# A change to a kernel

A Trainium2 kernel in Tile for eight cores. Each change is traced through the code before it is run; then its result is given, and at the end why.

## The inputs

From the reference program:

~~~python
D_MODEL = 1024
BATCH = 1
SEQ = 2048
DEPTH = 1
CHUNK = 64
EPS = 1e-6
NEG = -1e30
A_HEADS = 8
A_KV_HEADS = 2
A_HEAD_DIM = 64
A_WINDOW = 128
A_WIN_CHUNKS = A_WINDOW // CHUNK
B_HEADS = 8
B_HEAD_DIM = 64
B_KV_RANK = 128
IDX_HEADS = 8
IDX_DIM = 64
TOPK_MAX = 256
Q_BLOCK = 128
REL_BUCKETS = 32
REL_MAX_DIST = 128
N_BIAS_HEADS = A_HEADS + B_HEADS
D_FF = ((-(-8 * D_MODEL // 3)) + 255) // 256 * 256
A_Q_W = A_HEADS * A_HEAD_DIM
A_KV_W = A_KV_HEADS * A_HEAD_DIM
B_Q_W = B_HEADS * B_HEAD_DIM
IDX_Q_W = IDX_HEADS * IDX_DIM
SPLITS = [A_Q_W, A_KV_W, A_KV_W, B_Q_W, B_KV_RANK, IDX_Q_W, IDX_DIM, IDX_HEADS, D_MODEL, D_MODEL]
D_IN = sum(SPLITS)
kernel_name = "hybrid_swa_sink_dsa_gated_trunk"
_drawn_inputs = setup_float32
def setup_float32(seed: int = 0) -> dict:
    key = jax.random.key(0)
    ks = jax.random.split(key, 20)
    f32 = jnp.float32
    def nrm(k, shape, scale):
        return jax.random.normal(k, shape, f32) * scale
    def gain(k, shape):
        return 1.0 + 0.02 * jax.random.normal(k, shape, f32)
    return {
        "x": jax.random.normal(ks[0], (BATCH, SEQ, D_MODEL), f32),
        "norm1_g": gain(ks[1], (DEPTH, D_MODEL)),
        "w_in": nrm(ks[2], (DEPTH, D_MODEL, D_IN), D_MODEL ** -0.5),
        "rel_bias": nrm(ks[3], (REL_BUCKETS, N_BIAS_HEADS), 0.5),
        "sinks": nrm(ks[4], (DEPTH, A_HEADS), 0.5),
        "kv_norm_g": gain(ks[5], (DEPTH, B_KV_RANK)),
        "w_uk": nrm(ks[6], (DEPTH, B_KV_RANK, B_HEAD_DIM), B_KV_RANK ** -0.5),
        "w_uv": nrm(ks[7], (DEPTH, B_KV_RANK, B_HEAD_DIM), B_KV_RANK ** -0.5),
        "w_branch_a": nrm(ks[8], (DEPTH, A_Q_W, D_MODEL), A_Q_W ** -0.5),
        "w_branch_b": nrm(ks[9], (DEPTH, B_Q_W, D_MODEL), B_Q_W ** -0.5),
        "w_out": nrm(ks[10], (DEPTH, D_MODEL, D_MODEL), D_MODEL ** -0.5),
        "norm2_g": gain(ks[11], (DEPTH, D_MODEL)),
        "w_ffn_gate": nrm(ks[12], (DEPTH, D_MODEL, D_FF), D_MODEL ** -0.5),
        "w_ffn_up": nrm(ks[13], (DEPTH, D_MODEL, D_FF), D_MODEL ** -0.5),
        "w_ffn_down": nrm(ks[14], (DEPTH, D_FF, D_MODEL), D_FF ** -0.5),
        "norm_f_g": gain(ks[15], (D_MODEL,)),
    }
def setup_float32(seed=0):
    import zlib
    import numpy as np
    out = dict(_drawn_inputs(seed))
    spreads = {}
    factors = {'norm1_g': 5.125, 'sinks': 8.0, 'kv_norm_g': 8.0, 'norm2_g': 3.851, 'norm_f_g': 2.862}
    for name, (base, spread) in spreads.items():
        noise = np.random.default_rng([zlib.crc32(name.encode()), seed]).standard_normal(out[name].shape)
        drawn = base * np.exp(spread * noise) if base else spread * noise
        out[name] = __import__('jax').numpy.asarray(drawn.astype(out[name].dtype))
    for name, factor in factors.items():
        out[name] = (out[name] * factor).astype(out[name].dtype)
    return out
def setup_inputs():
    return {k: jnp.asarray(v).astype(jnp.bfloat16) for k, v in setup_float32(0).items()}
~~~

## The kernel

This version passes the check below. Parts that the changes do not touch are left out, as marked.

~~~python
import concourse.bass as bass
from concourse import mybir
from concourse.masks import make_identity
from concourse.replica_groups import get_cc_xor_peer_info
F32 = mybir.dt.float32
BF = mybir.dt.bfloat16
FR = mybir.dt.float32r
AF = mybir.ActivationFunctionType
OP = mybir.AluOpType
AX = mybir.AxisListType.X
P = 128
D = 1024
KT = 8
DFF = 2816
NF = 22
EPS = 1e-6
NEG = -1e30
GROUPS = [list(range(8))]
SEGS = [(15, 0, 165), (14, 165, 192), (13, 192, 210), (12, 210, 224), (11, 224, 233), (10, 233, 240),
        (9, 240, 244), (8, 244, 248), (7, 248, 249), (6, 249, 250), (5, 250, 251), (4, 251, 252),
        (3, 252, 253), (2, 253, 254), (1, 254, 255), (0, 255, 256), (17, 256, 257), (18, 257, 258),
        (19, 258, 259), (20, 259, 260), (21, 260, 261), (22, 261, 262), (23, 262, 263), (24, 263, 267),
        (25, 267, 271), (26, 271, 278), (27, 278, 287), (28, 287, 301), (29, 301, 319), (30, 319, 346),
        (31, 346, 383)]
ROWW = 384
LAST = (0, 1, 6, 7, 2, 3, 4, 5)
BYDMA = 6
KF = 6
KA = 5
HAIR = 2.0 ** -20
DVE_COUNT = 11 * P
def input_shard_spec():
    return {}
def bcast_rows(ap1d, n=P):
    return ap1d.unsqueeze(0).partition_broadcast(n) if False else ap1d.unsqueeze(0).to_broadcast([n, ap1d.shape[0]])
class K:
    def __init__(self, tc, ins, outs):
        self.tc, self.nc, self.ins, self.outs = tc, tc.nc, ins, outs
        self.wdma = self.nc.sync
        self.pb, self.rb = 3, 2
    def rstd_of(self, sb, junk, src, n, name, behind=None):
        nc = self.nc
        ms = sb.tile([P, 1], F32, tag="sm_" + name + "a", bufs=2, name="ms")
        sq = nc.scalar.activation(junk, src, AF.Square, scale=float(n) ** -0.5, accum_out=ms[:])
        if behind:
            self.after(sq, behind)
        rs = sb.tile([P, 1], F32, tag="sm_" + name + "b", bufs=2, name="rs")
        nc.gpsimd.tensor_scalar(ms[:], ms[:], EPS, None, OP.add)
        self.rsop = nc.gpsimd.tensor_tensor(rs[:], ms[:], self.mhalf[:, 0:1], OP.pow).ins.name
        return rs
    def norm_h(self, sb, x, rs, hbf, hlo, c0):
        nc = self.nc
        h = sb.tile([P, D], F32, tag="r", bufs=self.rb, name="h")
        nc.vector.scalar_tensor_tensor(h[:], x, rs[:], self.g1b[:], OP.mult, OP.mult)
        self.to_cols(h[:], hbf, hlo, c0)
    def to_cols(self, h, hbf, hlo, c0):
        nc = self.nc
        for half in range(2):
            ps = self.ps.tile([P, 512], F32, tag="tp", bufs=2, name="pst")
# ... lines 60 to 62 left out
            v = ps[:].rearrange("p (k c) -> p k c", k=4)
            dst = hbf[:, half * 4:half * 4 + 4, c0:c0 + P]
            self.nop = nc.scalar.copy(dst, v).ins.name
            if hlo is None:
                continue
            nc.vector.tensor_tensor(hlo[:, half * 4:half * 4 + 4, c0:c0 + P], v, dst, OP.subtract)
    def krhs(self, kt, prow, b0, nb, hl=None):
        s0 = 15 - b0
        e = s0 - nb
        bs = slice(b0, b0 + nb) if b0 < 8 else slice(s0, e if e >= 0 else None, -1)
        cs = slice(0, P) if b0 < 8 else slice(P, 2 * P)
        return kt[prow, bs, cs] if hl is None else kt[prow, bs, hl, cs]
    def kblk(self, kt, prow, b):
        return kt[prow, b, 0:P] if b < 8 else kt[prow, 15 - b, P:2 * P]
    def vblk(self, b):
        return self.vg[:, b, 0:64] if b < 8 else self.vg[:, 15 - b, 64:128]
    def prologue(self):
        nc, tc, ins, per, ps = self.nc, self.tc, self.ins, self.per, self.ps
# ... lines 81 to 84 left out
        self.g1b = pro.tile([P, D], BF, name="g1b")
        nc.scalar.dma_start(out=self.g1b[:], in_=bcast_rows(ins["norm1_g"][0]))
        pid = nc.partition_id()
        self.pid = pid
        tab = pro.tile([16, 32], BF, name="tab")
        wI = pro.tile([P, KT, 720], BF, name="wI")
        kvg = pro.tile([P, 1], BF, name="kvg")
        wuk = pro.tile([P, 64], BF, name="wuk")
        wuv = pro.tile([P, 64], BF, name="wuv")
        xh = pro.tile([P, D], BF, name="xh")
        sk = pro.tile([P, 8], BF, name="sk")
        self.W = [per.tile([P, 4096], BF, name=f"W{i}") for i in range(4)]
        self.R = [per.tile([P, 4096], BF, name=f"R{i}") for i in range(3)]
        self.wi = 0
        self.xt = [per.tile([P, D], BF, name=f"x{t}") for t in range(2)]
        with tc.manual_schedule(engines={mybir.EngineType.SP}):
            for t in range(2):
                off = pid * P if t == 0 else (15 - pid) * P
                nc.sync.dma_start(out=self.xt[t][:], in_=ins["x"][0, bass.ds(off, P), :])
            nc.sync.dma_start(out=wI[:, 0:4, 8:720], in_=win[:, 0:4, 1280:1992])
            nc.sync.dma_start(out=wI[:, 4:8, 8:720], in_=win[:, 4:8, 1280:1992])
            nc.sync.dma_start(out=xh[0:64], in_=ins["x"][0, bass.ds(((pid * 2 + 31) & 31) * 64, 64), :])
            nc.sync.dma_start(out=xh[64:128], in_=ins["x"][0, bass.ds((15 - pid) * P - 64, 64), :])
            nc.sync.dma_start(out=kvg[:], in_=ins["kv_norm_g"][0].unsqueeze(1))
            nc.sync.dma_start(out=wuk[:], in_=ins["w_uk"][0])
            nc.sync.dma_start(out=wuv[:], in_=ins["w_uv"][0])
            with nc.allow_non_contiguous_dma("tiny table"):
                nc.sync.dma_start(out=tab[:], in_=ins["rel_bias"].rearrange("b h -> h b"))
            nc.sync.dma_start(out=sk[:], in_=bcast_rows(ins["sinks"][0]))
            self.wbq, self.waq, self.wkv = self.wcols(768, 512), self.wcols(0, 512), self.wcols(512, 256)
        self.g2b = per.tile([P, D], BF, name="g2b")
        self.gfb = per.tile([P, D], BF, name="gfb")
        self.kiT = per.tile([P, 8, 2, 256], BF, name="kiT")
        self.kbT = per.tile([P, 8, 256], FR, name="kbT")
        self.vg = per.tile([P, 8, P], BF, name="vg")
        pk1 = pro.tile([P, 2, 256], BF, name="pk1")
        pk2 = pro.tile([P, 256], FR, name="pk2")
        pv = pro.tile([P, P], BF, name="pv")
        self.mhalf = per.tile([P, 2], F32, name="mhalf")
        nc.vector.memset(self.mhalf[:], -0.5)
        warm = pro.tile([P, 1], F32, name="warm")
        with tc.high_priority():
            nc.scalar.activation(warm[:], self.mhalf[:, 0:1], AF.Square)
        self.idf = per.tile([P, P], F32, name="idf")
        self.idb = per.tile([P, P], BF, name="idb")
        self.accA = per.tile([P, 1024], F32, name="accA")
        self.accB = per.tile([P, 2048], F32, name="accB")
        hbf = per.tile([P, KT, 2 * P], BF, name="hbf")
        hlo = per.tile([P, KT, 2 * P], BF, name="hlo")
        self.hbf, self.hlo = hbf, hlo
        HL = (hbf, hlo)
        wukr = pro.tile([P, 2, 64], FR, name="wukr")
        wuvr = pro.tile([P, 64], FR, name="wuvr")
        kvgf = pro.tile([P, 1], F32, name="kvgf")
        latT = pro.tile([P, 256], FR, name="latT")
        self.hh = per.tile([P, KT, P], BF, name="hh")
        self.wq = per.tile([P, 16], F32, name="wq")
        self.it8 = per.tile([P, 8], F32, name="it8")
        self.sink = per.tile([P, 8], F32, name="sink")
        self.nsink = per.tile([P, 8], F32, name="nsink")
        self.lm = [per.tile([P, 2048], F32, name=f"lm{i}")[:] for i in range(2)]
        POOL = {mybir.EngineType.Pool}
        with tc.manual_schedule(engines=POOL):
            make_identity(nc, self.idf[:])
            nc.gpsimd.iota(self.accB[:], pattern=[[1, 2048]], base=0, channel_multiplier=0,
                           allow_small_or_imprecise_dtypes=True)
            nc.vector.tensor_copy(self.idb[:], self.idf[:])
            wu = ps.tile([P, 512], F32, tag="o", bufs=1, name="wu")
# ... lines 153 to 155 left out
            for i, x in enumerate(self.xt):
                junk = pro.tile([P, D], BF, tag="p", bufs=2, name="junk")
# ... lines 158 to 161 left out
            junk = pro.tile([P, D], BF, tag="p", bufs=2, name="junk")
            rss.append(self.rstd_of(pro, junk[:], xh[:], D, "n12", tdone))
            nc.gpsimd.tensor_copy(wI[:, :, 0:8], wI[:, :, 712:720])
            nc.gpsimd.tensor_scalar(self.accB[:], self.accB[:], -1e-33, 0.0, OP.mult, OP.add)
            nc.gpsimd.tensor_copy(self.accA[:], self.accB[:, :1024])
            nc.gpsimd.tensor_copy(kvgf[:], kvg[:])
            for c in range(2):
                nc.gpsimd.tensor_copy(wukr[:, c], wuk[:])
            nc.gpsimd.tensor_copy(wuvr[:], wuv[:])
            p1 = ps.tile([P, 512], F32, tag="ix", bufs=self.ixb, name="p1")
            i = 0
# ... lines 173 to 180 left out
            p2 = ps.tile([P, 2, 256], F32, tag="tp", bufs=2, name="p2")
# ... lines 182 to 188 left out
            with tc.collective(replica_groups=GROUPS, shared_outs=[self.kiT[:], self.kbT[:], self.vg[:]], sems=3) as cc:
                rv0, rv1, rv2 = cc.sems
                inc0 = cc.remote_dma_broadcast_einops(self.kiT[:], pk1[:], remote_sem=rv0, repeat="R p h f -> S p R h f")
                latn = pro.tile([P, 2, P], F32, name="latn")
                ms = pro.tile([P, 2], F32, name="msl")
                rs = pro.tile([P, 2], F32, name="rsl")
                for t in range(2):
                    junk = pro.tile([P, P], BF, tag="junk2", bufs=2, name="junk2")
                    nc.scalar.activation(junk[:], p2[:, t, 8:136], AF.Square, scale=128.0 ** -0.5, accum_out=ms[:, t:t + 1])
                nc.gpsimd.tensor_scalar(ms[:], ms[:], EPS, None, OP.add)
                nc.gpsimd.tensor_tensor(rs[:], ms[:], self.mhalf[:], OP.pow)
                for t in range(2):
                    nc.vector.tensor_scalar(latn[:, t], p2[:, t, 8:136], rs[:, t:t + 1], None, OP.mult)
                p3 = ps.tile([P, 512], F32, tag="tp", bufs=2, name="p3")
                for t in range(2):
# ... lines 204 to 206 left out
                p4 = ps.tile([P, 512], F32, tag="tp", bufs=2, name="p4")
                nc.tensor.matmul(p4[:, :256], wukr[:].rearrange("p a b -> p (a b)"), latT[:], start=True, stop=True)
                nc.scalar.copy(pk2[:], p4[:, :256])
                p5 = ps.tile([P, 512], F32, tag="tp", bufs=2, name="p5")
                for t in range(2):
                    nc.tensor.matmul(p5[:, t * 64:(t + 1) * 64], latT[:, t * P:(t + 1) * P], wuvr[:], start=True, stop=True)
                nc.vector.tensor_copy(pv[:], p5[:, :P])
                inc1 = cc.remote_dma_broadcast_einops(self.kbT[:], pk2[:], remote_sem=rv1, repeat="R p f -> S p R f")
                inc2 = cc.remote_dma_broadcast_einops(self.vg[:], pv[:], remote_sem=rv2, repeat="R p f -> S p R f")
                self.sent = cc.last_trigger.ins.name
                cc.wait_inc(rv0, inc0, acquire=[self.kiT[:]])
                cc.wait_inc(rv1, inc1, acquire=[self.kbT[:]])
                cc.wait_inc(rv2, inc2, acquire=[self.vg[:]])
            self.iqT = [per.tile([P, 2, 2, 256], BF, name=f"iqT{c2}") for c2 in range(2)]
            self.ri, self.pi, self.later = 0, 0, []
# ... lines 222 to 224 left out
            self.tg = per.tile([P, 16, 256], BF, name="tg")
            self.hx = self.tg[:].rearrange("p a b -> p (a b)").bitcast(F32)[:, 0:D]
            self.after(nc.vector.scalar_tensor_tensor(self.hx, xh[:], rss[2][:], self.g1b[:], OP.mult, OP.mult), kdone)
            self.M0 = per.tile([P, 1], F32, name="M0")
            nc.gpsimd.tensor_copy(self.sink[:], sk[:])
            nc.gpsimd.tensor_scalar(self.nsink[:], self.sink[:], -1.0, 0.0, OP.mult, OP.add)
            it8i = pro.tile([P, 8], mybir.dt.int32, name="it8i")
            nc.gpsimd.iota(it8i[:], pattern=[[1, 8]], base=0, channel_multiplier=0)
            nc.gpsimd.tensor_copy(self.it8[:], it8i[:])
            rowd = nc.dram_tensor("rowd", [2, 8, ROWW], BF)
            row = pro.tile([16, ROWW], F32, name="row")
            nc.gpsimd.memset(row[:, 383:384], 0.0)
            for b, s, e in SEGS:
                nc.gpsimd.tensor_copy(row[:, 383 - e:383 - s], tab[:, b:b + 1].to_broadcast([16, e - s]))
            rowa = pro.tile([16, ROWW], BF, name="rowa")
            nc.gpsimd.tensor_copy(rowa[:], row[:])
            c15 = pro.tile([16, 1], F32, name="c15")
            nc.gpsimd.tensor_copy(c15[:], tab[:, 15:16])
            rowb = pro.tile([16, ROWW], BF, name="rowb")
            nc.gpsimd.tensor_tensor(rowb[:], row[:], c15[:].to_broadcast([16, ROWW]), OP.subtract)
            nc.sync.dma_start(out=rowd[0], in_=rowa[0:8])
            nc.sync.dma_start(out=rowd[1], in_=rowb[8:16])
            self.row_ap = rowd[0, 0, 0:1]
        pro_cm.__exit__(None, None, None)
    def bias_tables(self, sb):
        nc = self.nc
        rvs = []
        for off, w in ((0, 192), (8 * ROWW, 256)):
            rv_ = sb.tile([P, 8, w], BF, name=f"rv{w}")
            nc.sync.dma_start(out=rv_[:], in_=bass.AP(self.row_ap.tensor, self.row_ap.offset + off,
                                                      [[1, P], [ROWW, 8], [1, w]]))
            rvs.append(rv_)
        nc.gpsimd.memset(rvs[0][0:64, :, 0:64], NEG)
        nc.gpsimd.memset(rvs[0][64:128, :, 128:192], NEG)
        self.biasA = rvs[0][:, :, ::-1]
        self.nbB = rvs[1][:, :, ::-1]
    def after(self, op, name):
        self.tc.add_manual_dep(op.ins, name,
                               mybir.DependencyInfo(mybir.DependencyClass.Sync, mybir.DependencyReason.DATA),
                               reason="order by hand")
    def after_send(self, load):
        self.after(load, self.sent)
    def iq_proj(self, w, c2):
        nc = self.nc
        for c in range(2):
            pq = self.ps.tile([P, 512], F32, tag="ix", bufs=self.ixb, name="pq")
            i = 0
            for H in (self.hbf, self.hlo):
                for k in range(KT):
                    nc.tensor.matmul(pq[:, :256], w[:, k, c * P:(c + 1) * P], H[:, k, :], start=i == 0, stop=i == 15)
                    i += 1
            nc.scalar.copy(self.iqT[c2][:, c, 0], pq[:, :256])
            nc.vector.tensor_tensor(self.iqT[c2][:, c, 1], pq[:, :256], self.iqT[c2][:, c, 0], OP.subtract)
    def wtile(self, parts):
        w = self.W[self.wi % len(self.W)]
        self.wi += 1
        for (view, src) in parts:
            self.wdma.dma_start(out=view(w), in_=src)
        return w
    def wcols(self, c0, n):
        w = self.wtile([(lambda w: w[:, :8 * n].rearrange("p (k c) -> p k c", k=8), self.win[:, :, c0:c0 + n])])
        return w[:, :8 * n].rearrange("p (k c) -> p k c", k=8)
    def wrows(self, src, k0, nk):
        v = src.rearrange("(k p) c -> p k c", p=P)
        w = self.wtile([(lambda w: w[:, :nk * 1024].rearrange("p (k c) -> p k c", k=nk), v[:, k0:k0 + nk, :])])
        return w[:, :nk * 1024].rearrange("p (k c) -> p k c", k=nk)
    def idx(self, t, b0, b1, hps=range(4), later=None):
        nc = self.nc
        acc = self.accA if t == 0 else self.accB
        for hp in hps:
            self.ri += 1
            r = self.lm[self.ri % 2].rearrange("p (e c) -> p e c", e=2)
            for g0 in range(b0, b1, 4):
# ... lines 298 to 301 left out
                px = [self.ps.tile([P, 512], F32, tag=tag, bufs=bufs, name="ix") for _ in range(2)]
                for i, (qh, kh) in enumerate(((0, 0), (0, 1), (1, 0))):
                    for e in range(2):
                        pr = slice(64 * e, 64 * e + 64)
                        nc.tensor.matmul(px[e][:, :w], self.iqT[hp // 2][pr, hp % 2, qh, t * P:(t + 1) * P],
                                         self.krhs(self.kiT, pr, g0, nb, kh), start=i == 0, stop=i == 2)
# ... lines 308 to 310 left out
            def add(hp=hp, r=r, cuts=((b0, bm), (bm, b1)) if b1 - b0 > 1 else ((b0, b1),)):
                for e in range(2):
                    h = hp * 2 + e
                    for c0, c1 in cuts:
                        a = acc[:, c0 * P:c1 * P]
                        nc.vector.scalar_tensor_tensor(a, r[:, e, (c0 - b0) * P:(c1 - b0) * P],
                                                       self.wq[:, t * 8 + h:t * 8 + h + 1], a, OP.mult, OP.add)
            if later is None:
                add()
            else:
                later.append(add)
    def topk(self, sb, tiles):
# ... lines 323 to 326 left out
        for t, bl, acc in tiles:
            n = (bl + 1) * P
            mb = (self.iqT[0][:].rearrange("p a b c -> p (a b c)")[:, :n] if t == 0 else
                  sb.tile([P, n], BF, tag=f"mb{t}", bufs=1, name="mb")[:])
# ... lines 331 to 337 left out
            else:
                jk, u = kb[:, 0:n], sb.tile([P, 2048], BF, tag="p", bufs=self.pb, name="u")[:, :n]
            S.append((t, n, acc, mb, jk, u))
        def s1(t, nm):
            return sb.tile([P, 1], F32, tag=f"k{t}{nm}", bufs=2, name=nm)
# ... lines 343 to 352 left out
        def bisect(lo0, width, iters, act):
# ... lines 354 to 384 left out
            return cand
        lo = bisect(-1.0, 2.0, 9, [t for t, *_ in S if t == 0 and len(S) > 1])
        for t, n, acc, mb, jk, u in S:
            rM2, nf = s1(t, "rM2"), s1(t, "nf")
# ... lines 389 to 401 left out
        for t, n, acc, mb, jk, u in S:
            z = self.lm[t][:, :n]
            v.scalar_tensor_tensor(z, jk, NEG, acc, OP.mult, OP.add)
            z8s[t] = sb.tile([P, 8], F32, tag="z8", bufs=2, name="z8")
            v.max(z8s[t][:], z)
        for t, n, acc, mb, jk, u in S:
# ... lines 408 to 410 left out
            oh = sb.tile([P, 8], F32, tag="oh", bufs=2, name="oh")
            v.tensor_scalar(oh[:], self.it8[:], rk[:], None, OP.is_equal)
            oz = sb.tile([P, 8], F32, tag="oz", bufs=2, name="oz")
# ... lines 414 to 418 left out
    def hold(self, op):
        if self.held:
            self.after(op, self.held)
            self.held = None
    def attn(self, sb, t, bl, mb, *fill):
# ... lines 424 to 431 left out
        else:
            ring = [self.lm[0], self.lm[1], self.kiT[:].rearrange("p a b c -> p (a b c)").bitcast(F32),
                    self.accB[:]]
        (nc.gpsimd if t else nc.vector).tensor_tensor(mn[:, :, :nw], self.nbB[:, :, 256 - nw:],
                                mb[:, n - nw:].unsqueeze(1).to_broadcast([P, 8, nw]), OP.add)
        den = sb.tile([P, 8], F32, tag="den", bufs=2, name="den")
        po = self.ps.tile([P, 512], F32, tag="o", bufs=1, name="po")
# ... lines 439 to 442 left out
        def qk(hp, ga, gb):
            pss = [self.ps.tile([P, 512], F32, tag="ix", bufs=self.ixb, name="lx") for _ in range(2)]
            cuts = sorted({ga, gb} | ({8} if ga < 8 < gb else set()))
            for a, b in zip(cuts[:-1], cuts[1:]):
                for e in range(2):
                    pr = slice(64 * e, 64 * e + 64)
                    nc.tensor.matmul(pss[e][:, (a - ga) * P:(b - ga) * P], self.bqT[pr, hp, t * P:(t + 1) * P],
                                     self.krhs(self.kbT, pr, a, b - a), start=True, stop=True)
            for e in range(2):
                h = hp * 2 + e
                in1 = mn[:, h, :nw] if ga == near0 else mb[:, ga * P:gb * P]
                nm = sb.tile([P, 1], F32, tag=f"nm{e}", bufs=3, name="nm")
# ... lines 455 to 458 left out
                if gb == bl + 1:
                    ps_[h] = p = sb.tile([P, 2048], BF, tag="p", bufs=self.pb, name="p")
                    exps[h] = nc.scalar.activation(p[:, :n], lms[h][:, :n], AF.Exp, bias=nm[:], scale=-1.0,
                                                   accum_out=den[:, h:h + 1]).ins.name
                    pTs[h] = pT = sb.tile([P, 16, P], BF, tag="pT4", bufs=3, name="pT")
                    if h < BYDMA:
                        nc.sync.dma_start_transpose(out=pT[:, :bl + 1, :], in_=p[:, :n])
        def trans(h, g0):
            nb = min(8, bl + 1 - g0)
            tp = self.ps.tile([P, 8, P], BF, tag="tp", bufs=2, name="tp")
            for j in range(nb):
                nc.tensor.transpose(tp[:, j], ps_[h][:, (g0 + j) * P:(g0 + j + 1) * P], self.idb[:])
            if h % 2:
                nc.vector.tensor_copy(pTs[h][:, g0:g0 + nb], tp[:, :nb])
            else:
                nc.scalar.copy(pTs[h][:, g0:g0 + nb], tp[:, :nb])
        def beside(h):
            self.held = exps[h]
            for _ in range(fill[1]):
                next(fill[0], None)
            self.held = None
        def pv(h, g0):
            for b in range(g0, min(g0 + 8, bl + 1)):
                nc.tensor.matmul(po[:, h * 64:h * 64 + 64], pTs[h][:, b], self.vblk(b), start=b == 0, stop=b == bl)
        for hp in range(5):
# ... lines 484 to 491 left out
            seq = sorted([((i + 0.5) / len(front), 0, f) for i, f in enumerate(front)] +
                         [((i + 0.6) / len(back), 1, f) for i, f in enumerate(back)], key=lambda e: e[:2])
            for _, _, (fn, *args) in seq:
                fn(*args)
        for _ in fill[0]:
            pass
        rd = sb.tile([P, 8], F32, tag="rd", bufs=2, name="rd")
        nc.vector.reciprocal(rd[:], den[:])
        self.finish_o(sb, po, rd, self.obT[:, :, t * P:(t + 1) * P])
    def finish_o(self, sb, po, rd, dst, behind=None):
        nc = self.nc
        o = sb.tile([P, 8, 64], BF, tag="onat", bufs=2, name="onat")
        op = nc.vector.tensor_tensor(o[:], po[:].rearrange("p (h d) -> p h d", h=8),
                                     rd[:].unsqueeze(2).to_broadcast([P, 8, 64]), OP.mult)
        if behind:
            self.after(op, behind)
        tp = self.ps.tile([P, 8, P], BF, tag="tp", bufs=2, name="tpo")
        of = o[:].rearrange("p h d -> p (h d)")
        for j in range(4):
            nc.tensor.transpose(tp[:, j], of[:, j * P:(j + 1) * P], self.idb[:])
        nc.scalar.copy(dst, tp[:, :4])
    def proj(self, sb, r):
        nc, ps = self.nc, self.ps
        HL = (self.hbf, self.hlo)
        hh = self.hh
        waq, wkv, wbq = self.waq, self.wkv, self.wbq
        self.bqT = sb.tile([P, 4, 256], FR, tag="bqT", bufs=1, name="bqT")
        aqT = sb.tile([P, 4, 256], FR, tag="t4", bufs=1, name="aqT")
        for w, dst, XS in ((wbq, self.bqT, HL), (waq, aqT, HL[:1])):
            for c2 in range(2):
                pq = ps.tile([P, 512], F32, tag="mm", bufs=self.mmb, name="pq2")
                for c_ in range(2):
                    c = c2 * 2 + c_
                    i = 0
                    for H in XS:
                        for k in range(KT):
                            nc.tensor.matmul(pq[:, c_ * 256:c_ * 256 + 256], w[:, k, c * P:(c + 1) * P], H[:, k, :],
                                             start=i == 0, stop=i == 8 * len(XS) - 1)
                            i += 1
                nc.scalar.activation(dst[:, c2 * 2:c2 * 2 + 2, :], pq[:].rearrange("p (a b) -> p a b", a=2), AF.Copy, scale=0.125)
        self.aqT = aqT
        self.akd = []
        for g in range(2):
            pk = ps.tile([P, 512], F32, tag="mm", bufs=self.mmb, name="pk")
# ... lines 536 to 540 left out
            ak = sb.tile([P, 2, 192], FR, tag=f"akd{g}", bufs=1, name="akd")
# ... lines 542 to 544 left out
        pv = ps.tile([P, 512], F32, tag="mm", bufs=self.mmb, name="pv2")
# ... lines 546 to 549 left out
        self.av = sb.tile([P, 3, P], BF, tag="av", bufs=1, name="av")
        nc.scalar.copy(self.av[:], pv[:, :384].rearrange("p (a b) -> p a b", a=3))
    def gates(self, sb, cs):
        nc, ps = self.nc, self.ps
        for c in cs:
            w = self.wcols(1992 + c * 512, 512)
            for b2 in range(2):
                pg = ps.tile([P, 512], F32, tag="mm", bufs=self.mmb, name="pg")
                for b_ in range(2):
                    b = b2 * 2 + b_
                    for k in range(KT):
                        self.hold(nc.tensor.matmul(pg[:, b_ * 256:b_ * 256 + 256], w[:, k, b * P:(b + 1) * P],
                                                   self.hbf[:, k, :], start=k == 0, stop=k == 7))
                        if k == 3 or k == 7 and b_ == 0:
                            yield
                j = c * 4 + b2 * 2
                with self.tc.high_priority():
                    nc.scalar.activation(self.tg[:, j:j + 2, :], pg[:].rearrange("p (a b) -> p a b", a=2), AF.Tanh, scale=0.5)
                yield
    def mixa(self, sb, t, r):
        nc = self.nc
        first = r == 0 and t == 0
        j0 = 64 if first else 0
        w = 192 - j0
        den = sb.tile([P, 8], F32, tag="dena", bufs=2, name="dena")
        nm = sb.tile([P, 8], F32, tag="nma", bufs=2, name="nma")
        pall = sb.tile([P, 2048], BF, tag="p", bufs=self.pb, name="pa")[:, :1536].rearrange("p (h c) -> p h c", h=8)
        for g in range(2):
            px = [self.ps.tile([P, 512], F32, tag="ix", bufs=self.ixb, name="px") for _ in range(2)]
            for i in range(2):
                for e in range(2):
                    h = g * 4 + i * 2 + e
                    pr = slice(64 * e, 64 * e + 64)
                    nc.tensor.matmul(px[e][:, i * 192:i * 192 + w], self.aqT[pr, h // 2, t * P:(t + 1) * P],
                                     self.akd[g][pr, t, j0:], start=True, stop=True)
            lm = sb.tile([P, 2, 384], F32, tag="r", bufs=self.rb, name="lma")
# ... lines 586 to 594 left out
        es = sb.tile([P, 8], F32, tag="es", bufs=2, name="es")
# ... lines 596 to 598 left out
        rd = sb.tile([P, 8], F32, tag="rda", bufs=2, name="rda")
        nc.vector.reciprocal(rd[:], den[:])
        behind = yield
        po = self.ps.tile([P, 512], F32, tag="o", bufs=1, name="poa")
        tp = self.ps.tile([P, 8, P], BF, tag="tp", bufs=2, name="tpa")
        for h in range(8):
            nc.tensor.transpose(tp[:, h], pall[:, h, 64:192], self.idb[:])
        pT = sb.tile([P, 16, P], BF, tag="pT4", bufs=3, name="pTa")[:, :8]
        nc.scalar.copy(pT[:], tp[:])
        hr = slice(64 * t, 64 * t + 64)
        if not first:
            tph = self.ps.tile([P, 8, P], BF, tag="tp", bufs=2, name="tph")
            for h in range(8):
                nc.tensor.transpose(tph[hr, h], pall[:, h, 0:64], self.idb[:])
            pTh = sb.tile([P, 16, P], BF, tag="pT4", bufs=3, name="pTh")[:, :8]
# ... lines 614 to 622 left out
    def resident(self):
        ins = self.ins
        wb = ins["w_branch_b"][0].rearrange("(k p) c -> p k c", p=P)
        wo = ins["w_out"][0].rearrange("(k p) c -> p k c", p=P)
        self.pre = [r[:].rearrange("p (k c) -> p k c", k=4) for r in self.R]
        for r, src in zip(self.pre, (wb, wo[:, 0:4], wo[:, 4:8])):
            self.nc.sync.dma_start(out=r, in_=src)
    def branch_a(self):
        nc = self.nc
        w = self.wrows(self.ins["w_branch_a"][0], 0, 4)
        for b2 in range(4):
            pm = self.ps.tile([P, 512], F32, tag="mm", bufs=self.mmb, name="pma")
# ... lines 635 to 642 left out
    def wffn(self, c):
        cs = slice(c * 256, c * 256 + 256)
        wg = self.ins["w_ffn_gate"][0].rearrange("(k p) c -> p k c", p=P)
        wu = self.ins["w_ffn_up"][0].rearrange("(k p) c -> p k c", p=P)
        w = self.wtile([
            (lambda w: w[:].rearrange("p (k c) -> p k c", k=8)[:, :, 0:256], wg[:, :, cs]),
            (lambda w: w[:].rearrange("p (k c) -> p k c", k=8)[:, :, 256:512], wu[:, :, cs])])
        return w[:].rearrange("p (k c) -> p k c", k=8)
    def mix(self, sb, t, x1):
        nc, ps = self.nc, self.ps
        wb, *wo = self.pre
        ts_ = slice(t * P, (t + 1) * P)
        mT = sb.tile([P, 8, P], BF, name="mT")
        for half in range(2):
            pm = ps.tile([P, 512], F32, tag="mm", bufs=self.mmb, name="pm")
            for j in range(4):
                b = half * 4 + j
                for k in range(4):
                    self.hold(nc.tensor.matmul(pm[:, j * P:(j + 1) * P], wb[:, k, b * P:(b + 1) * P],
                                               self.obT[:, k, ts_], start=k == 0, stop=k == 3))
            bs = slice(half * 4, half * 4 + 4)
            m = sb.tile([P, 4, P], F32, tag="r", bufs=self.rb, name="m")
            nc.vector.scalar_tensor_tensor(m[:], self.tg[:, 8 + half * 4:12 + half * 4, ts_], 1.0,
# ... lines 666 to 668 left out
        for c in range(2):
            pm = ps.tile([P, 512], F32, tag="mm", bufs=self.mmb, name="pm1")
            for k in range(8):
                self.hold(nc.tensor.matmul(pm[:], mT[:, k], wo[k // 4][:, k % 4, c * 512:(c + 1) * 512],
                                           start=k == 0, stop=k == 7))
            nc.vector.scalar_tensor_tensor(x1[:, c * 512:(c + 1) * 512], pm[:], 0.5,
                                           self.xt[t][:, c * 512:(c + 1) * 512], OP.mult, OP.add)
            yield
        h2 = self.iqT[1][:].rearrange("p a b c -> p (a b c)")
        rs = self.rstd_of(sb, h2, x1, D, "n2")
        nc.vector.scalar_tensor_tensor(h2, x1, rs[:], self.g2b[:], OP.mult, OP.mult)
        tp = ps.tile([P, 8, P], BF, tag="mm", bufs=self.mmb, name="tp2")
        for k in range(8):
            nc.tensor.transpose(tp[:, k], h2[:, k * P:(k + 1) * P], self.idb[:])
        nc.scalar.copy(self.h2T[:, :, ts_], tp[:])
        yield
    def ffn_unit(self, sb, c, t, tag="mm"):
        nc = self.nc
        wv = self.wchunk(c)
        ts_ = slice(t * P, (t + 1) * P)
        pf = self.ps.tile([P, 4, P], F32, tag=tag, bufs=self.mmb if tag == "mm" else 2, name="pfu")
        for q in range(4):
            for k in range(8):
                self.hold(nc.tensor.matmul(pf[:, q], wv[:, k, q * P:(q + 1) * P], self.h2T[:, k, ts_],
                                           start=k == 0, stop=k == 7))
            if q == 1:
                tt = sb.tile([P, 2, P], F32, tag="fu", bufs=2, name="fu")
                nc.scalar.activation(tt[:], pf[:, 0:2], AF.Tanh, scale=0.5)
                yield
        nc.vector.scalar_tensor_tensor(tt[:], tt[:], 1.0, pf[:, 0:2], OP.add, OP.mult)
        nc.vector.tensor_tensor(self.ffx(t, c), tt[:], pf[:, 2:4], OP.mult)
        yield
    def wchunk(self, c):
        if c not in self.fw:
            self.fw[c] = self.wffn(c)
        return self.fw[c]
    def ffx(self, t, c):
        if t == 0 and c < KF:
            return self.hbf[:].rearrange("p k c -> p (k c)").rearrange("p (f c) -> p f c", c=P)[:, c * 2:c * 2 + 2]
        return self.ffT[:, c * 2:c * 2 + 2, t * P:(t + 1) * P]
    def tail(self, sb):
        nc, ps, ins = self.nc, self.ps, self.ins
        h2T = self.h2T
        x1 = [self.accA[:], self.accB[:, 0:D]]
        self.held = None
        self.wdma = nc.sync
        for _ in self.mix(sb, 1, x1[1]):
            pass
        for c in range(KA, KF):
            for _ in self.ffn_unit(sb, c, 0, "tp"):
                pass
        for y in self.yg + [self.yr]:
            self.after(nc.gpsimd.memset(y[:], 0.0), self.rsop)
        self.ffT = ffT = sb.tile([P, NF, 256], BF, name="ffT")
        for c in range(KF, NF // 2):
            wv = self.wchunk(c)
            tag, bufs = ("mm", self.mmb) if (c - KF) % 2 else ("ix", self.ixb)
            pf = [ps.tile([P, 512], F32, tag=tag, bufs=bufs, name="pf") for _ in range(2)]
            for q in ((0, P), (P, 2 * P)) if c < KF + 2 else ((0, 2 * P),):
                for gu in range(2):
                    for j in range(2):
                        for k in range(8):
                            nc.tensor.matmul(pf[gu][:, j * 256 + q[0]:j * 256 + q[1]],
                                             wv[:, k, gu * 256 + j * P:gu * 256 + (j + 1) * P],
                                             h2T[:, k, q[0]:q[1]], start=k == 0, stop=k == 7)
            tt = sb.tile([P, 512], F32, tag="ft", bufs=2, name="ft")
            nc.scalar.activation(tt[:], pf[0][:], AF.Tanh, scale=0.5)
            nc.vector.scalar_tensor_tensor(tt[:], tt[:], 1.0, pf[0][:], OP.add, OP.mult)
            nc.vector.tensor_tensor(ffT[:, c * 2:c * 2 + 2, :], tt[:].rearrange("p (a b) -> p a b", a=2),
                                    pf[1][:].rearrange("p (a b) -> p a b", a=2), OP.mult)
        for c in range(KF):
            self.fw.pop(c, None)
            for _ in self.ffn_unit(sb, c, 1):
                pass
        wd = [self.wrows(ins["w_ffn_down"][0], c * 4, 4 if c < 5 else 2) for c in range(6)]
        with self.tc.collective(replica_groups=GROUPS, shared_outs=[y[:] for y in self.yg] + [self.yr[:]], sems=9) as cc:
            self.down(sb, wd, x1[0])
            self.send(cc, [(self.yg[0], slice(0, D), self.yo[0][:], 8)])
            self.nc.sync.dma_start(out=self.outs[0][0, 0:D, :].rearrange("(b p) c -> p b c", p=P), in_=self.yg[0][:])
            self.down_last(sb, cc, wd, x1[1])
    def down_cols(self, t, wd, x1, ms, cs, tag="ix"):
        nc = self.nc
        pd = self.ps.tile([P, 512], F32, tag=tag, bufs=self.ixb, name="pd")[:, :cs.stop - cs.start]
        for f in range(NF):
            nc.tensor.matmul(pd, self.ffx(t, f // 2)[:, f % 2], wd[f // 4][:, f % 4, cs], start=f == 0, stop=f == NF - 1)
        nc.vector.scalar_tensor_tensor(x1[:, cs], pd, 0.5, x1[:, cs], OP.mult, OP.add)
        junk = self.iqT[1][:].rearrange("p a b c -> p (a b c)")
        nc.scalar.activation(junk[:, cs], x1[:, cs], AF.Square, scale=D ** -0.5, accum_out=ms)
    def down(self, sb, wd, x1):
        nc = self.nc
        ms = sb.tile([P, 2], F32, name="ms2")
        for c in range(2):
            cs = slice(c * 512, c * 512 + 512)
            self.down_cols(0, wd, x1, ms[:, c:c + 1], cs)
            nc.vector.tensor_tensor(x1[:, cs], x1[:, cs], self.gfb[:, cs], OP.mult)
        mt = sb.tile([P, 1], F32, name="mt2")
        nc.vector.scalar_tensor_tensor(mt[:], ms[:, 0:1], EPS, ms[:, 1:2], OP.add, OP.add)
        rs = sb.tile([P, 1], F32, name="rs2")
        nc.gpsimd.tensor_tensor(rs[:], mt[:], self.mhalf[:, 0:1], OP.pow)
        nc.scalar.activation(self.yo[0][:, 0:384], x1[:, 0:384], AF.Copy, scale=rs[:])
        nc.vector.tensor_scalar(self.yo[0][:, 384:], x1[:, 384:], rs[:], None, OP.mult)
    def down_last(self, sb, cc, wd, x1):
        nc = self.nc
        ms = sb.tile([P, 3], F32, name="ms3")
        mt = sb.tile([P, 2], F32, name="mt3")
        rs = sb.tile([P, 1], F32, name="rs3")
        for i, (c0, c1) in enumerate(((0, 512), (512, 768), (768, D))):
            cs = slice(c0, c1)
            self.down_cols(1, wd, x1, ms[:, i:i + 1], cs)
            nc.vector.tensor_tensor(self.yo[1][:, cs], x1[:, cs], self.gfb[:, cs], OP.mult)
            if i == 1:
                nc.vector.scalar_tensor_tensor(mt[:, 0:1], ms[:, 0:1], EPS, ms[:, 1:2], OP.add, OP.add)
            if i < 2:
                self.send(cc, [(self.yg[1], cs, self.yo[1][:, cs], None)])
        nc.vector.tensor_tensor(mt[:, 1:2], mt[:, 0:1], ms[:, 2:3], OP.add)
        self.send(cc, [(self.yg[1], cs, self.yo[1][:, cs], None), (self.yr, slice(0, 1), rs[:], None)], 4,
                  lambda: nc.gpsimd.tensor_tensor(rs[:], mt[:, 1:2], self.mhalf[:, 0:1], OP.pow))
        with self.tc.If(self.pid == 0):
            for i in LAST:
                y, f = self.yg[1][:, i, :], self.yr[:, i, :]
                nc.vector.tensor_scalar(y[:, 0:704], y[:, 0:704], f, None, OP.mult)
                nc.scalar.activation(y[:, 704:], y[:, 704:], AF.Copy, scale=f)
                nc.sync.dma_start(out=self.outs[0][0, (15 - i) * P:(16 - i) * P, :], in_=y)
    def send(self, cc, parts, wait=0, factor=None):
        for arm in self.tc.SwitchCoreId([mybir.EngineType.Pool], n=128):
            rank = arm.logical % 8
            to = get_cc_xor_peer_info(arm.logical, rank)
            for dst, cs, src, sem in parts:
                if factor and dst is self.yr:
                    factor()
                cc.remote_dma(dst[:, rank, cs], src, remote_sem=cc.sems[rank if sem is None else sem], pid=to.peer_pid,
                              routing_id=to.peer_routing_id, dma_engine_mask=to.peer_dma_mask)
            if rank == 0:
                incs = [get_cc_xor_peer_info(arm.logical + i, i).peer_dma_mask.bit_count() for i in range(8)]
                if parts[0][3] is not None:
                    cc.wait_inc(cc.sems[8], sum(incs), acquire=[self.yg[0][:]])
                for i in LAST if wait else ():
                    cc.wait_inc(cc.sems[i], incs[i] * wait, acquire=[self.yg[1][:, i, :], self.yr[:, i, :]])
    def run(self):
        nc, tc = self.nc, self.tc
        self.ixb, self.mmb = 3, 2
        with tc.sbuf_pool(name="per", bufs=1) as per, tc.psum_pool(name="ps", bufs=1) as ps:
            self.per, self.ps = per, ps
            self.prologue()
            self.oaT = per.tile([P, 4, 256], BF, name="oaT")
            self.obT = per.tile([P, 4, 256], BF, name="obT")
            self.h2T = per.tile([P, 8, 256], BF, name="h2T")
            self.yo = [per.tile([P, D], BF, name=f"yo{t}") for t in range(2)]
            with tc.sbuf_pool(name="mid", bufs=1) as mid:
                self.bias_tables(mid)
                self.after_send(nc.sync.dma_start(out=self.g2b[:], in_=bcast_rows(self.ins["norm2_g"][0])))
                self.after_send(nc.sync.dma_start(out=self.gfb[:], in_=bcast_rows(self.ins["norm_f_g"][:])))
                for r in tc.Switch(self.pid, 8):
                    self.arm(r)
            with tc.sbuf_pool(name="tail", bufs=1) as sb:
                self.yg = [sb.tile([P, 8, D], BF, name=f"yg{t}") for t in range(2)]
                self.yr = sb.tile([P, 8, 1], F32, name="yr")
                self.W = self.W + [l.bitcast(BF) for l in self.lm] + self.R
                self.wi = 4
                self.tail(sb)
    def arm(self, r):
        tc = self.tc
        bA, bB = r, 15 - r
        self.wi = 3
        with tc.sbuf_pool(name=f"arm{r}", bufs=1) as sb:
            self.ri, self.pi = 4, 8
            for add in self.later:
                add()
            self.nc.vector.tensor_reduce(self.M0[:], self.accB[:, 0:1024], AX, OP.max, apply_absolute_value=True)
            if bA >= 2:
                self.idx(0, 0, bA + 1)
            if bB >= 8:
                self.idx(1, 8, bB + 1)
            self.to_cols(self.hx, self.hh, None, 0)
            self.proj(sb, r)
            mb = self.topk(sb, [(0, bA, self.accA[:, :(bA + 1) * P]), (1, bB, self.accB[:, :(bB + 1) * P])])
            parts = [self.mixa(sb, t, r) for t in range(2)]
            for p in parts:
                next(p)
            parts[0].send(self.lastred)
            parts[1].send(self.maskop[0 if bA >= 2 else 1])
            self.held = None
            for _ in self.gates(sb, (0, 1, 2, 3)):
                pass
            self.resident()
            self.fw = {}
            self.wdma = self.nc.gpsimd
            def beside_b():
                yield from self.mix(sb, 0, self.accA[:])
                for c in range(KA):
                    yield from self.ffn_unit(sb, c, 0)
            self.attn(sb, 0, bA, mb[0], self.branch_a(), 1)
            self.attn(sb, 1, bB, mb[1], beside_b(), 2)
            for c in range(KA, KA + 4):
                self.wchunk(c)
def kernel(tc, ins, outs):
    K(tc, ins, outs).run()
~~~

## The check

Each version is built for the chip and then run in the instruction-level simulator with its race detector on. The run must end, and the outputs must be finite and agree with the reference within bounds. A version can fail by a data race, a semaphore race, a deadlock, NaN or inf, wrong values, a read of memory that it has not written, or a refusal by the build. The simulator fills memory that was never written with NaN and refuses most reads of bytes that still belong to an earlier tile. Tile gives a tile its slot at its first write; tiles of one tag take their slots in the order in which the code first writes them, while other ready work may be reordered; a deadlock over slots is found when the kernel is built.

## Change 1, to the kernel above

~~~diff
--- before.py
+++ after.py
@@ -717,7 +717,7 @@
         for c in range(KA, KF):
             for _ in self.ffn_unit(sb, c, 0, "tp"):
                 pass
-        for y in self.yg + [self.yr]:
+        for y in self.yg:
             self.after(nc.gpsimd.memset(y[:], 0.0), self.rsop)
         self.ffT = ffT = sb.tile([P, NF, 256], BF, name="ffT")
         for c in range(KF, NF // 2):
@@ -741,7 +741,7 @@
             for _ in self.ffn_unit(sb, c, 1):
                 pass
         wd = [self.wrows(ins["w_ffn_down"][0], c * 4, 4 if c < 5 else 2) for c in range(6)]
-        with self.tc.collective(replica_groups=GROUPS, shared_outs=[y[:] for y in self.yg] + [self.yr[:]], sems=9) as cc:
+        with self.tc.collective(replica_groups=GROUPS, shared_outs=[y[:] for y in self.yg], sems=9) as cc:
             self.down(sb, wd, x1[0])
             self.send(cc, [(self.yg[0], slice(0, D), self.yo[0][:], 8)])
             self.nc.sync.dma_start(out=self.outs[0][0, 0:D, :].rearrange("(b p) c -> p b c", p=P), in_=self.yg[0][:])
@@ -771,7 +771,7 @@
         nc = self.nc
         ms = sb.tile([P, 3], F32, name="ms3")
         mt = sb.tile([P, 2], F32, name="mt3")
-        rs = sb.tile([P, 1], F32, name="rs3")
+        rs = self.yo[1][:, D:D + 2].bitcast(F32)
         for i, (c0, c1) in enumerate(((0, 512), (512, 768), (768, D))):
             cs = slice(c0, c1)
             self.down_cols(1, wd, x1, ms[:, i:i + 1], cs)
@@ -781,29 +781,28 @@
             if i < 2:
                 self.send(cc, [(self.yg[1], cs, self.yo[1][:, cs], None)])
         nc.vector.tensor_tensor(mt[:, 1:2], mt[:, 0:1], ms[:, 2:3], OP.add)
-        self.send(cc, [(self.yg[1], cs, self.yo[1][:, cs], None), (self.yr, slice(0, 1), rs[:], None)], 4,
-                  lambda: nc.gpsimd.tensor_tensor(rs[:], mt[:, 1:2], self.mhalf[:, 0:1], OP.pow))
+        nc.gpsimd.tensor_tensor(rs, mt[:, 1:2], self.mhalf[:, 0:1], OP.pow)
+        cs = slice(cs.start, D + 2)
+        self.send(cc, [(self.yg[1], cs, self.yo[1][:, cs], None)], 3)
         with self.tc.If(self.pid == 0):
             for i in LAST:
-                y, f = self.yg[1][:, i, :], self.yr[:, i, :]
+                y, f = self.yg[1][:, i, :D], self.yg[1][:, i, D:D + 2].bitcast(F32)
                 nc.vector.tensor_scalar(y[:, 0:704], y[:, 0:704], f, None, OP.mult)
                 nc.scalar.activation(y[:, 704:], y[:, 704:], AF.Copy, scale=f)
                 nc.sync.dma_start(out=self.outs[0][0, (15 - i) * P:(16 - i) * P, :], in_=y)
-    def send(self, cc, parts, wait=0, factor=None):
+    def send(self, cc, parts, wait=0):
         for arm in self.tc.SwitchCoreId([mybir.EngineType.Pool], n=128):
             rank = arm.logical % 8
             to = get_cc_xor_peer_info(arm.logical, rank)
             for dst, cs, src, sem in parts:
-                if factor and dst is self.yr:
-                    factor()
-                cc.remote_dma(dst[:, rank, cs], src, remote_sem=cc.sems[rank if sem is None else sem], pid=to.peer_pid,
+                cc.remote_dma(dst[:, rank, cs].bitcast(F32), src.bitcast(F32), remote_sem=cc.sems[rank if sem is None else sem], pid=to.peer_pid,
                               routing_id=to.peer_routing_id, dma_engine_mask=to.peer_dma_mask)
             if rank == 0:
                 incs = [get_cc_xor_peer_info(arm.logical + i, i).peer_dma_mask.bit_count() for i in range(8)]
                 if parts[0][3] is not None:
                     cc.wait_inc(cc.sems[8], sum(incs), acquire=[self.yg[0][:]])
                 for i in LAST if wait else ():
-                    cc.wait_inc(cc.sems[i], incs[i] * wait, acquire=[self.yg[1][:, i, :], self.yr[:, i, :]])
+                    cc.wait_inc(cc.sems[i], incs[i] * wait, acquire=[self.yg[1][:, i, :]])
     def run(self):
         nc, tc = self.nc, self.tc
         self.ixb, self.mmb = 3, 2
@@ -813,7 +812,7 @@
             self.oaT = per.tile([P, 4, 256], BF, name="oaT")
             self.obT = per.tile([P, 4, 256], BF, name="obT")
             self.h2T = per.tile([P, 8, 256], BF, name="h2T")
-            self.yo = [per.tile([P, D], BF, name=f"yo{t}") for t in range(2)]
+            self.yo = [per.tile([P, D + 16 * t], BF, name=f"yo{t}") for t in range(2)]
             with tc.sbuf_pool(name="mid", bufs=1) as mid:
                 self.bias_tables(mid)
                 self.after_send(nc.sync.dma_start(out=self.g2b[:], in_=bcast_rows(self.ins["norm2_g"][0])))
@@ -821,8 +820,7 @@
                 for r in tc.Switch(self.pid, 8):
                     self.arm(r)
             with tc.sbuf_pool(name="tail", bufs=1) as sb:
-                self.yg = [sb.tile([P, 8, D], BF, name=f"yg{t}") for t in range(2)]
-                self.yr = sb.tile([P, 8, 1], F32, name="yr")
+                self.yg = [sb.tile([P, 8, D + 16 * t], BF, name=f"yg{t}") for t in range(2)]
                 self.W = self.W + [l.bitcast(BF) for l in self.lm] + self.R
                 self.wi = 4
                 self.tail(sb)
~~~

### Trace

1. The diff, hunk by hunk.
- Hunk 1: the memset loop in `tail` covers `self.yg` only; `yr` is dropped.
- Hunk 2: `shared_outs` of the collective loses `yr`; `sems=9` stays.
- Hunk 3: `rs` in `down_last` becomes `self.yo[1][:, D:D + 2].bitcast(F32)`.
- Hunk 4: the pow leaves the switch arm and is traced before the last `send`. `cs` becomes 768..1026, the wait factor goes from 4 to 3, the factor `f` is read from `yg[1]`, `send` loses `factor`, both DMA sides are bitcast to F32, and the acquire list drops `yr`.
- Hunk 5: `yo[1]` is 1040 wide, `yo[0]` 1024.
- Hunk 6: `yg[1]` is `[P, 8, 1040]`, `yg[0]` stays `[P, 8, 1024]`; `yr` goes.

2. Is any old name left? `self.yr` stood in the memset loop, `shared_outs`, the last send, the reader, the acquire list and the allocation; all six are edited. `rs[:]` in `down_last` stood in the factor lambda and the part tuple, both removed. `gpsimd.tensor_tensor(rs, ...)` takes `rs` as a view already. The two other callers of `send` pass no factor: the yg[0] send and the `i < 2` sends. Nothing dangling.

3. Do the widths survive the bitcast? yg[0]: `slice(0, D)`, 1024 bf16 to 512 F32 on both sides; row step 1024, even. yg[1], i=0: 0..512 gives 256 F32. i=1: 512..768 gives 128 F32. Last: 768..1026 is 258 bf16, 129 F32, on both sides. Start of the last slice for rank 0 is element 768; for rank 3, 3*1040+768 = 3888; for rank 7, 7*1040+768 = 8048. All even, so F32 start bytes are multiples of 4 (7776 for rank 3). Partition steps are 8320 elements in yg[1], 1040 in yo[1], both even. The Trainium skill's SBUF page asks that an operand start at a multiple of its element size; these do, given a tile base aligned to 4. Source and destination are both F32, so no cast is asked of the DMA and it moves bytes. The unbitcast producers write the same bytes as bf16.

4. Is `rs` a legal operand? `yo[1][:, 1024:1026]` starts at byte 2048 of the row and is four bytes, `[P, 1]` F32. The pow runs on Pool, inputs `mt[:, 1:2]` and `mhalf[:, 0:1]`, all SBUF, all `[P, 1]` F32. The reader's `f` is at element i*1040+1024; for i=7 that is 8304, byte 16608, a multiple of 4. It serves as a per-partition F32 scalar in `tensor_scalar` and as `scale` in the activation, as `yr` F32 did. Legal in both.

5. Does every byte read have a writer? The last send reads yo[1] 768..1026. Bytes for 768..1024 come from `nc.vector.tensor_tensor(self.yo[1][:, cs], ...)` at i=2, where `cs` is still slice(768, 1024); it is rebound only after the loop. Bytes for 1024..1026 come from the pow. Elements 1026..1039 of yo[1] are never written; does anything read them? The three sends end at 512, 768 and 1026, so no. In yg[1] the memset covers all 1040, and the reader uses `:D` and `D:D + 2`. The yg[0] output DMA takes `self.yg[0][:]`, still exactly 1024 wide, matching its DRAM view. No unwritten byte is reached.

6. Is the moved pow ordered against its neighbours? In program order: `mt[:, 1:2]` is written on Vector, Pool pow reads it and writes yo[1] 1024..1026, then the arm's remote DMA reads 768..1026. Pool queue order alone would not make the pow's result visible to the DMA; the dependency must come from Tile's tracking of yo[1]. The pow writes through a view of the yo[1] tile and the DMA reads an overlapping view of that same tile, so the read-after-write is recorded. The Vector write of 768..1024 already crossed into the switch the same way. Earlier sends read 0..512 and 512..768, disjoint from what the pow writes.

7. Semaphore counts. Sender of rank 3 to core 0: i=0 posts incs[3] on sems[3], i=1 posts incs[3], the last posts incs[3]. Total 3*incs[3]; the removed yr part was the fourth. `self.send(..., 3)` gives `wait_inc(cc.sems[3], incs[3] * 3)`. Could it be met early? Only these three sends touch sems[3], so only all three complete reach the sum. Rank 0 and rank 7 run the same loop with their own semaphore. sems[8] receives only the yg[0] send, sum(incs) once, and `parts[0][3]` is 8 there, None in the others. The full count means all data landed, by the skill's DMA page, which suits the factor riding in the same transfer.

8. Removed waits. The yr acquire is gone; does something cover the factor? `acquire=[self.yg[1][:, i, :]]` spans 0..1040 of row i, factor included. LAST = (0, 1, 6, 7, 2, 3, 4, 5) is all eight rows, each acquired before the `If`. Inside it, Vector rewrites 0..704, ScalarE 704..1024, and both only read 1024..1026. The output DMA reads `y`, `[P, 1024]`, after both through tracked accesses. No engine writes the factor while another reads it.

9. Can a peer's write meet core 0's memset? The memset covers the wider yg[1] and precedes the collective, whose `shared_outs` still lists both yg tiles. Removing yr removes both its memset and its remote writes, so nothing unlisted is a remote target.

10. Values. Is the factor the right one? `mt[:, 1:2]` is the sum of three mean-square pieces plus EPS, raised to -0.5, as before; it is F32 bits carried untouched through the byte move. Row i of yg[1] gets rank i's y and its own factor. The multiply is unchanged.

11. Space. yo[1] grows 32 bytes per partition, yg[1] 256, yr leaves. The arms see only the 32 bytes. Parts of topk that allocate are left out, so that total cannot be formed. The printed tail peak comes to about 148,480 + 56,900 = 205,380 bytes against about 212,800, some 7 KiB spare.

12. Weighing. No step found a fault. The riskiest access is the 129-element F32 view over yo[1] 768..1026, mixing Vector's bf16 bytes and Pool's F32 factor. It is closed by both writers being traced on yo[1] ahead of the send, and on the receiving side by `incs[i] * wait` with wait 3. Residual doubt is how the builder takes a bitcast of a sliced view and the 32 bytes in the arms. The forecast is that the version passes.

Verdict before the run: it passes the check (chance of passing: 82 in 100).

### Result

The version passed the check.

## Why change 1 passed

A near version produced NaN or inf:

~~~text
concourse.bass_interp.WorkerFailure: Worker process crashed during simulation: 1 (exit code 1)
Worker 1 raised bass_rust.NonfiniteError: yo1_573 has 1 nan elements, 0.0030281007751937986%
~~~

From that version to this one:

~~~diff
--- before.py
+++ after.py
@@ -796,5 +796,5 @@
             to = get_cc_xor_peer_info(arm.logical, rank)
             for dst, cs, src, sem in parts:
-                cc.remote_dma(dst[:, rank, cs], src, remote_sem=cc.sems[rank if sem is None else sem], pid=to.peer_pid,
+                cc.remote_dma(dst[:, rank, cs].bitcast(F32), src.bitcast(F32), remote_sem=cc.sems[rank if sem is None else sem], pid=to.peer_pid,
                               routing_id=to.peer_routing_id, dma_engine_mask=to.peer_dma_mask)
             if rank == 0:
~~~

The delicate access is the last send. Its source `self.yo[1][:, cs]`, with `cs = slice(cs.start, D + 2)`, mixes bf16 results with one F32 factor that `rs = self.yo[1][:, D:D + 2].bitcast(F32)` lays over two bf16 places.

The near version sent that slice as bf16 and failed with `yo1_573 has 1 nan elements, 0.0030281007751937986%`. One element in 33,024 is that percentage, and 33,024 is 128 × 258, the shape of the last send. One NaN, not 128 or 256, argues against unwritten bytes: the pow fills both halves in every partition. The message does not name the column, but the passing run differs only in the views and its outputs are finite, so neither a bf16 result nor a whole factor was NaN. What remains is the low half of one finite factor, with all eight bf16 exponent bits set and a nonzero fraction.

`cc.remote_dma(dst[:, rank, cs].bitcast(F32), src.bitcast(F32), ...)` makes it 129 F32 elements. The factor is then read as itself. In each other pair the upper bf16 supplies the exponent and is finite, so no pair reads as NaN. The bytes moved are the same.

The deciding rule comes from the message and the code: the simulator tests elements under the access's dtype. The Trainium skill's element-alignment rule is met. The count is right as well: three sends on each of `cc.sems[0]` to `cc.sems[7]`, `wait` 3.

On a chip. No chip run of this version is shown, and a pass in the simulator leaves that open.

The trace in hindsight. The forecast was right, but the reason the bitcast is needed was missed: steps 3 and 10 treat it as a neutral move ("it moves bytes", "F32 bits carried untouched") and never ask what the two halves of the factor mean as bf16. Steps 5 and 7 carried the verdict: every sent byte has a writer, and three sends, each adding `incs[i]`, meet `incs[i] * wait` with 3.

Step 2 is false in "all six are edited": `self.yr` stood in seven places, `dst is self.yr` in `send` being the seventh, also removed.

The result settles step 12's doubts about the bitcast of a sliced view and the 32 bytes in the arms, whose total rested on left-out lines.

To carry over. When an F32 value is packed into a bf16 tile and sent with it, check the dtype under which the transfer reads those bytes: half of a finite F32 can be a bf16 NaN, and the simulator's finiteness check goes by the view.
